# A change to a kernel

A Trainium2 kernel in raw Bass. Each change is traced through the code before it is run; then its result is given, and at the end why.

## The inputs

From the reference program:

~~~python
D_MODEL = 2048
BATCH = 1
SEQ = 256
DEPTH = 2
HEAD_DIM = 128
N_SB_HEADS = D_MODEL // (2 * HEAD_DIM)
N_FOX_HEADS = D_MODEL // (2 * HEAD_DIM)
SB_WIDTH = N_SB_HEADS * HEAD_DIM
FOX_WIDTH = N_FOX_HEADS * HEAD_DIM
IN_WIDTH = 3 * SB_WIDTH + 3 * FOX_WIDTH + N_FOX_HEADS
N_MLA_HEADS = 16
Q_LORA_RANK = 512
KV_LORA_RANK = 512
QK_NOPE_DIM = 128
QK_ROPE_DIM = 64
QK_HEAD_DIM = QK_NOPE_DIM + QK_ROPE_DIM
V_HEAD_DIM = 128
DOWN_WIDTH = Q_LORA_RANK + KV_LORA_RANK + QK_ROPE_DIM
D_FF = 4 * D_MODEL
BLOCK_Q = 128
ROPE_THETA = 10000.0
EPS = 1e-6
FORGET_BIAS_CENTER = 3.0
N_EVEN = (DEPTH + 1) // 2
N_ODD = DEPTH // 2
kernel_name = "hybrid_stickbreak_fox_mla_sqrelu"
_drawn_inputs = setup_inputs
def setup_inputs(seed: int = 0) -> dict:
    key = jax.random.key(seed)
    ks = jax.random.split(key, 24)
    def dense(k, shape, fan_in):
        return jax.random.normal(k, shape, jnp.float32) * (fan_in ** -0.5)
    def gain(k, shape):
        return 1.0 + 0.02 * jax.random.normal(k, shape, jnp.float32)
    x = jax.random.normal(ks[0], (BATCH, SEQ, D_MODEL), jnp.float32)
    offsets = jax.random.randint(ks[1], (BATCH, 1), 0, 2048, dtype=jnp.int32)
    positions = offsets + jnp.arange(SEQ, dtype=jnp.int32)[None, :]
    return {
        "x": x,
        "positions": positions,
        "ln_mix_g": gain(ks[2], (DEPTH, D_MODEL)),
        "ln_mlp_g": gain(ks[3], (DEPTH, D_MODEL)),
        "sf_w_in": dense(ks[4], (N_EVEN, D_MODEL, IN_WIDTH), D_MODEL),
        "sf_b_f": FORGET_BIAS_CENTER + 0.1 * jax.random.normal(ks[5], (N_EVEN, N_FOX_HEADS), jnp.float32),
        "fox_q_g": gain(ks[6], (N_EVEN, HEAD_DIM)),
        "fox_k_g": gain(ks[7], (N_EVEN, HEAD_DIM)),
        "sf_w_o": dense(ks[8], (N_EVEN, SB_WIDTH + FOX_WIDTH, D_MODEL), SB_WIDTH + FOX_WIDTH),
        "mla_w_down": dense(ks[9], (N_ODD, D_MODEL, DOWN_WIDTH), D_MODEL),
        "mla_q_a_g": gain(ks[10], (N_ODD, Q_LORA_RANK)),
        "mla_kv_a_g": gain(ks[11], (N_ODD, KV_LORA_RANK)),
        "mla_w_uq": dense(ks[12], (N_ODD, Q_LORA_RANK, N_MLA_HEADS * QK_HEAD_DIM), Q_LORA_RANK),
        "mla_w_ukv": dense(ks[13], (N_ODD, KV_LORA_RANK, N_MLA_HEADS * (QK_NOPE_DIM + V_HEAD_DIM)), KV_LORA_RANK),
        "mla_q_g": gain(ks[14], (N_ODD, QK_HEAD_DIM)),
        "mla_k_g": gain(ks[15], (N_ODD, QK_HEAD_DIM)),
        "mla_w_o": dense(ks[16], (N_ODD, N_MLA_HEADS * V_HEAD_DIM, D_MODEL), N_MLA_HEADS * V_HEAD_DIM),
        "mlp_w_up": dense(ks[17], (DEPTH, D_MODEL, D_FF), D_MODEL),
        "mlp_w_down": dense(ks[18], (DEPTH, D_FF, D_MODEL), D_FF),
    }
def setup_inputs(seed=0):
    import zlib
    import numpy as np
    out = dict(_drawn_inputs(seed))
    spreads = {}
    factors = {'ln_mix_g': 3.981,
     'sf_b_f': 40.848,
     'fox_q_g': 8.0,
     'fox_k_g': 8.0,
     'mla_q_a_g': 8.0,
     'mla_kv_a_g': 8.0,
     'mla_q_g': 8.0,
     'mla_k_g': 8.0}
    for name, (base, spread) in spreads.items():
        noise = np.random.default_rng([zlib.crc32(name.encode()), seed]).standard_normal(out[name].shape)
        drawn = base * np.exp(spread * noise) if base else spread * noise
        out[name] = __import__('jax').numpy.asarray(drawn.astype(out[name].dtype))
    for name, factor in factors.items():
        out[name] = (out[name] * factor).astype(out[name].dtype)
    return out
~~~

## The kernel

This version passes the check below. Parts that the changes do not touch are left out, as marked.

~~~python
from contextlib import ExitStack
import math
import numpy as np
import concourse.bass as bass
from concourse import mybir
F32 = mybir.dt.float32
F32R = mybir.dt.float32r
I32 = mybir.dt.int32
ALU = mybir.AluOpType
ACT = mybir.ActivationFunctionType
AX_X = mybir.AxisListType.X
P = 128
T = 256
TT = T // P
D = 2048
KT = D // P
HD = 128
NHG = 8
D_FF = 8192
NB = D_FF // D
RANK = 512
NOPE, ROPE = 128, 64
HALF = ROPE // 2
QKD = NOPE + ROPE
EPS = 1e-6
THETA = 10000.0
NEG = -1e30
SB_SCALE = HD ** -0.5
MLA_SCALE = QKD ** -0.5
N = 512
AHEAD = 4
SLOTS = 4
GROUPS = 4
def plan_chunks():
    def full(matrix, col, width=N, k_tiles=KT):
        return [(matrix, 4, 4 * P * l, col, width) for l in range(k_tiles // 4)]
# ... lines 37 to 54 left out
MLP_PIECES = NB * 64
# ... lines 56 to 59 left out
P_END = P_MLP1 + MLP_PIECES
def pieces_of(chunks, start):
    out, n = {}, start
    for _, _, loads in chunks:
        for _, kts, _, _, width in loads:
            out[n] = out[n + 1] = (kts // 2, width)
            n += 2
    return out
SHAPES = {**pieces_of(MIX0, P_MIX0), **pieces_of(MIX1, P_MIX1)}
def shape_of(n):
    return SHAPES.get(n, (2, N))
def chunk_starts(chunks, start):
    out, n = {}, start
    for name, _, loads in chunks:
        out[name] = n
        n += 2 * len(loads)
    return out
AT0, AT1 = chunk_starts(MIX0, P_MIX0), chunk_starts(MIX1, P_MIX1)
ROWS0 = {c[0]: n for n, c in enumerate(x for x in MIX0 if x[1] != "cols")}
ROWS1 = {c[0]: n + len(ROWS0) for n, c in enumerate(x for x in MIX1 if x[1] != "cols")}
UP0, UP1 = 0, 4 * NB
ADDED_WO0, ADDED_MLP0, ADDED_WO1, ADDED_MLP1 = 0, 4, 4 + 4 * NB, 8 + 4 * NB
DOWN_BANK = (4, 6, 0, 2)
GAIN_COL = (0, 32, 16, 48)
NORM_ADDED = (0, ADDED_WO0, ADDED_MLP0 + 4 * (NB - 1), ADDED_WO1)
def rows_bank(no):
    return 2 * ((no if no < len(ROWS0) else no - len(ROWS0)) % 2)
def out_bank(c):
    return 2 * ((c + 1) % 2)
def up_set(c):
    return (c + 1) % 2
def plan_steps():
    plan = {}
    def at(n, *steps):
        plan.setdefault(n, []).extend(steps)
    base = [AT0[f"q{g}"] for g in range(GROUPS)]
    for g in range(GROUPS):
        for e in range(4 if g else 0):
            h = 4 * (g - 1) + e
            for what, j in (("scores", 0), ("probs", 2), ("out", 4)):
                at(base[g] + 6 * e + j, (what, h))
        at(base[g] + 12, ("turn", 4 * g))
        at(base[g] + 14, ("turn", 4 * g + 1))
        at(base[g] + 20, ("turn", 4 * g + 2))
        at(base[g] + 22, ("turn", 4 * g + 3))
    o = AT0["o0"]
    for e in range(4):
        at(o + e + 2, ("probs", 12 + e))
    for e in range(4):
        at(min(o + e + 3, o + 5), ("out", 12 + e))
    for e in range(4):
        at(o + e, ("scores", 12 + e))
    at(2, ("square_x", 0))
    at(4, ("square_x", 1))
    at(5, ("first_r", 0))
    at(6, ("gains", 0))
    at(9, ("angles", 0))
    at(11, ("sines", 0))
    for o in (AT0["o0"], AT1["o0"]):
        for c in range(3):
            at(o + 8 * (c + 1) + 2, ("turn_x", c))
    at(AT1["ckv"] + 2, ("turn_x", 3))
    at(AT1["ckv"] + 4, ("norm_rows", 0))
    at(AT1["cq"] + 3, ("turn_c", 0))
    at(AT1["cq"] + 5, ("turn_c", 1))
    at(AT1["ukv0"], ("turn_c", 2), ("turn_c", 3))
    for g in range(8):
        b = [AT1[f"ukv{g + i}"] if g + i < 8 else AT1["o0"] for i in range(2)]
        k, q, ropes = (16 + 3 * g + i for i in range(3))
        if g < 7:
            at(b[1] + 1, ("turn", k))
            at(b[1] + 2, ("turn", q))
            at(b[1] + 3, ("turn", ropes))
    for g in range(6):
        b = [AT1[f"ukv{g + i}"] if g + i < 8 else AT1["o0"] + 4 * (g + i - 8) for i in range(4)]
        h = 16 + 2 * g
        at(b[2] + 1, ("scores", h))
        at(b[2] + 2, ("scores", h + 1))
        at(b[2] + 3, ("probs", h))
        at(b[3], ("out", h), ("probs", h + 1))
        at(b[3] + 1, ("out", h + 1))
    o = AT1["o0"]
    at(o, ("scores", 28), ("turn", 37))
    at(o + 1, ("turn", 38), ("scores", 29))
    at(o + 2, ("turn", 39), ("probs", 28))
    at(o + 3, ("out", 28), ("probs", 29), ("scores", 30))
    at(o + 4, ("out", 29), ("probs", 30), ("scores", 31))
    at(o + 5, ("probs", 31), ("out", 30), ("out", 31))
    for at_, chunks in ((AT0, MIX0), (AT1, MIX1)):
        for name, kind, loads in chunks:
            if kind == "rows":
                at(at_[name] + 2 * len(loads) - 1, ("rows", name))
            elif kind == "narrow":
                at(at_[name] + 1, ("narrow", name))
                at(at_[name] + 2, ("rows", name))
    for n in (AT0["o0"] - 1, AT0["o0"] + 5, AT1["o0"] - 1, AT1["o0"] + 5):
        at(n, ("split", 0))
    plan[AT1["o0"] - 1].sort(key=lambda step: ("turn", "rows", "probs", "split").index(step[0]))
    for n in [*range(P_MIX0, P_MLP0), *range(P_MIX1, P_MLP1)]:
        if not any(what == "split" for what, _ in plan.get(n, [])):
            plan.setdefault(n, []).insert(0, ("split", 0))
    return plan
STEPS = plan_steps()
def steps_after(n):
    return STEPS.get(n, [])
def build(nc, x, positions, ln_mix_g, ln_mlp_g, sf_w_in, sf_b_f, fox_q_g, fox_k_g, sf_w_o,
          mla_w_down, mla_q_a_g, mla_kv_a_g, mla_w_uq, mla_w_ukv, mla_q_g, mla_k_g, mla_w_o,
          mlp_w_up, mlp_w_down, out):
    matrices = {"w_in": sf_w_in[0], "w_o": sf_w_o[0], "w_down": mla_w_down[0], "w_ukv": mla_w_ukv[0],
                "w_uq": mla_w_uq[0], "mla_w_o": mla_w_o[0]}
    with ExitStack() as ctx:
        def sb(name, shape, dt=F32):
            return ctx.enter_context(nc.sbuf_tensor(name, shape, dt))
        def sem(name):
            return ctx.enter_context(nc.semaphore(name))
        x_tok = sb("x_tok", [P, TT, D])
        h = sb("h", [P, KT, 2, T], F32R)
        a = sb("a", [P, KT, 2, T], F32R)
        raw = sb("raw", [P, SLOTS, 4 * N])
        halves = sb("halves", [P, SLOTS, 2, 2 * N], F32R)
        nat = sb("nat", [P, 2, TT, N])
        mix = sb("mix", [P, 8192])
        heads = sb("heads", [P, 7, 3 * P])
        side = sb("side", [P, 4, P])
        ident = sb("ident", [P, P])
        ones = sb("ones", [P, P])
        tri_ge = sb("tri_ge", [P, P])
        tri_le = sb("tri_le", [P, P])
        ones_gt = sb("ones_gt", [P, 2 * P])
        sb_mask = sb("sb_mask", [P, 3 * P])
        sm_mask = sb("sm_mask", [P, 3 * P])
        gains = sb("gains", [P, 76])
        q_gain = sb("q_gain", [P, 2])
        rope_g = sb("rope_g", [P, 2, ROPE])
        b_f = sb("b_f", [P, NHG])
        fl = sb("fl", [P, 3, TT, NHG])
        log_f = sb("log_f", [P, TT, NHG])
        pos_i = sb("pos_i", [P, TT], I32)
        pos_f = sb("pos_f", [P, TT])
        inv_freq = sb("inv_freq", [P, HALF])
        rope_c = sb("rope_c", [P, 2, TT, ROPE])
        rope_s = sb("rope_s", [P, 2, TT, ROPE])
        kpe_ss = sb("kpe_ss", [P, TT])
        st = sb("st", [P, 4, 8])
        ss_x = sb("ss_x", [P, TT])
        ss_c = sb("ss_c", [P, TT, 4])
        r2_tok = sb("r2_tok", [P, TT])
        r_tok = sb("r_tok", [P, TT])
        mx = sb("mx", [P, 2, 2])
        nmx = sb("nmx", [P, 2, 2])
        row_sum = sb("row_sum", [P, 2, 2])
        row_inv = sb("row_inv", [P, 2, 2])
        qT = mix[:, 0:2048].rearrange("p (b h t) -> p b h t", b=2, h=4)
        kT = mix[:, 2048:4096].rearrange("p (b h t) -> p b h t", b=2, h=4)
        v_tok = mix[:, 4096:6144].rearrange("p (b s n) -> p b s n", b=2, s=TT)
        qT1 = mix[:, 0:1024].rearrange("p (b h t) -> p b h t", b=2, h=2)
        kT1 = mix[:, 1024:2048].rearrange("p (b h t) -> p b h t", b=2, h=2)
        rT1 = mix[:, 2048:3072].rearrange("p (b w t) -> p b w t", b=2, w=2)
        kv_tok = mix[:, 3072:6144].rearrange("p (b s h w n) -> p b s h w n", b=3, s=TT, h=2, w=2)
        q_tok = mix[:, 6144:6912].rearrange("p (s h n) -> p s h n", s=TT, h=2)
        k_tok = mix[:, 6912:7424].rearrange("p (s h n) -> p s h n", s=TT, h=2)
        q_rot = mix[:, 7424:7936].rearrange("p (w s h n) -> p w s h n", w=2, s=TT, h=2)
        k_rot = mix[:, 7936:8192].rearrange("p (s h n) -> p s h n", s=TT, h=2)
        o_buf = nat[:, 1, :, T:2 * T]
        narrow_t = nat[:, 0, 0]
        sq_tok = nat[:, 0].rearrange("p s n -> p (s n)")[:, 0:4 * QKD].rearrange("p (m n) -> p m n", m=4)
        gain_in = nat[0:32, 0, 0, 0:P], nat[0:44, 0, 1, 0:P]
        decay = side[:].rearrange("p (b s) t -> p b s t", b=2)
        kpe = side[:, 0].rearrange("p (s n) -> p s n", s=TT)
        kpe_r = side[:, 1].rearrange("p (s n) -> p s n", s=TT)
        kpe_t = side[:, 2].rearrange("p (s n) -> p s n", s=TT)
        ang = heads[:, 2, 0:2 * TT * HALF].rearrange("p (w s n) -> p w s n", w=2, s=TT)
        trig_n = heads[:, 3, 0:TT * HALF].rearrange("p (s n) -> p s n", s=TT)
        trig = heads[:, 4, 0:2 * TT * HALF].rearrange("p (w s n) -> p w s n", w=2, s=TT)
        s_buf = nat[:, 0].rearrange("p s (k t) -> p (s k) t", t=T)
        y_buf = nat[:, 1].rearrange("p s (k t) -> p (s k) t", t=T)
        zm, e0, sp, w_t = (lambda b: heads[:, b], heads[:, 2], lambda b: heads[:, 3 + b], lambda b: heads[:, 5 + b])
        def out_on_pool(n):
            return 16 <= n < 30
        def latent_tile(k):
            return a[:, 12 + k] if k < 4 else h[:, k]
        psum = ctx.enter_context(nc.psum_tensor("psum", [P, 8, N], F32))
        SCORES, PROBS, OUT, TURN = psum[:, 4], psum[:, 5], psum[:, 6], psum[:, 7]
        raw_loaded = [sem(f"raw_loaded{i}") for i in range(SLOTS)]
        x_loaded = [sem(f"x_loaded{c}") for c in range(4)]
        first_loaded = sem("first_loaded")
        gain0_loaded = sem("gain0_loaded")
        pos_loaded, gains_loaded, vecs_loaded = sem("pos_loaded"), sem("gains_loaded"), sem("vecs_loaded")
        hi_done, lo_done = sem("hi_done"), sem("lo_done")
        pieces_used = sem("pieces_used")
        r_ready = sem("r_ready")
        rows_read, cols_read = sem("rows_read"), sem("cols_read")
        right_read = sem("right_read")
        consts = sem("consts")
        const_step = sem("const_step")
        x_turned, h_hi = sem("x_turned"), sem("h_hi")
        gains_turned, gains_ready = sem("gains_turned"), sem("gains_ready")
        y_done, y_hi = sem("y_done"), sem("y_hi")
        split_done = sem("split_done")
        x_added = sem("x_added")
        sq_done = sem("sq_done")
        rows_stat, rows_ln = sem("rows_stat"), sem("rows_ln")
        squared = sem("squared")
        narrow_out, narrow_done = sem("narrow_out"), sem("narrow_done")
        normed = sem("normed")
        trig_args, trig_done, rope_ready = sem("trig_args"), sem("trig_done"), sem("rope_ready")
        logf_in, logf_abs, logf_ln, logf_ready = sem("logf_in"), sem("logf_abs"), sem("logf_ln"), sem("logf_ready")
        turned, turn_read = sem("turned"), sem("turn_read")
        c_turned, c_hi, c_ready = sem("c_turned"), sem("c_hi"), sem("c_ready")
        q_scaled, q_roped = sem("q_scaled"), sem("q_roped")
        pool_step = sem("pool_step")
        scores_done, scores_read = sem("scores_done"), sem("scores_read")
        decay_ready = sem("decay_ready")
        max_ready = sem("max_ready")
        exp_done = sem("exp_done")
        probs_ready = sem("probs_ready")
        probs_turned, probs_read, probs_t = sem("probs_turned"), sem("probs_read"), sem("probs_t")
        out_done, out_hi, out_ready = sem("out_done"), sem("out_hi"), sem("out_ready")
        out_copied = sem("out_copied")
        rk_ready, k_scaled = sem("rk_ready"), sem("k_scaled")
        act_step, dve_step = sem("act_step"), sem("dve_step")
        x_half, out_stored = sem("x_half"), sem("out_stored")
        block = ctx.enter_context(nc.Block())
        def flat(kts, width):
            return kts * width
        def narrow(n):
            return shape_of(n)[1] in (NHG, ROPE)
        def raw_piece(n):
            kts, width = shape_of(n)
            size = flat(kts, width)
            piece = raw[:, (n // 2) % SLOTS, (n % 2) * size:(n % 2 + 1) * size]
            return piece.rearrange("p (k n) -> p k n", k=kts) if narrow(n) else piece
        def narrow_piece(n):
            kts, width = shape_of(n)
            return halves[:, n % SLOTS].rearrange("p w n -> p (w n)")[:, 0:2 * kts * width]\
                .rearrange("p (k w n) -> p k w n", k=kts, w=2)
        def half_piece(n, which):
            kts, width = shape_of(n)
            if narrow(n):
                return narrow_piece(n)[:, :, which]
            return halves[:, n % SLOTS, which, 0:flat(kts, width)]
        gain_rows = [(ln_mlp_g.rearrange("l (k p) -> (l k) p", p=P), 0, 32),
                     (mla_q_a_g.rearrange("a (k p) -> (a k) p", p=P), 34, 4),
                     (mla_kv_a_g.rearrange("a (k p) -> (a k) p", p=P), 38, 4),
                     (fox_q_g, 32, 1), (fox_k_g, 33, 1), (mla_q_g[:, 0:NOPE], 42, 1), (mla_k_g[:, 0:NOPE], 43, 1)]
        @block.sync
        def _(sp_):
            def free_slot(load, extra=0):
                if load >= SLOTS:
                    sp_.wait_ge(lo_done, 2 * load - 2 * SLOTS + 2 + 2 * extra)
                    if not isinstance(extra, int):
                        sp_.nop()
            def straight(chunks, load):
                for _, _, loads in chunks:
                    for matrix, kts, row, col, width in loads:
                        free_slot(load)
                        dst = raw[:, load % SLOTS, 0:kts * width].rearrange("p (k n) -> p k n", k=kts)
                        src = matrices[matrix][row:row + kts * P, col:col + width].rearrange("(k p) n -> p k n", p=P)
                        if load == 0:
                            sp_.dma_start(dst[:, 0:2], src[:, 0:2]).then_inc(first_loaded, 16)
                            load_x(1)
                            sp_.dma_start(dst[:, 2:4], src[:, 2:4]).then_inc(raw_loaded[0], 16)
                            load_x(2)
                            load_x(3)
                        else:
                            sp_.dma_start(dst, src).then_inc(raw_loaded[load % SLOTS], 16)
                        load += 1
                        if load == 2:
                            for src, first, count in gain_rows:
                                sp_.dma_start(gain_in[1][first:first + count], src).then_inc(gains_loaded, 16)
                            sp_.dma_start(pos_i[:], positions[0].rearrange("(s p) -> p s", p=P),
                                          allow_slow_non_contiguous=True).then_inc(pos_loaded, 16)
                            for dst, src in ((rope_g[:, 0, :], mla_q_g[0, NOPE:QKD]),
                                             (rope_g[:, 1, :], mla_k_g[0, NOPE:QKD]), (b_f[:], sf_b_f[0])):
                                sp_.dma_start(dst, src.partition_broadcast(P)).then_inc(vecs_loaded, 16)
            def mlp(layer, load0):
                w_up, w_down = mlp_w_up[layer], mlp_w_down[layer]
                with sp_.Fori(0, NB) as b:
                    for c in range(8):
                        for l in range(4):
                            load = load0 + 4 * c + l
                            free_slot(load, 32 * b)
                            dst = raw[:, load % SLOTS].rearrange("p (k n) -> p k n", k=4)
                            if c < 4:
                                src = w_up[4 * P * l:4 * P * (l + 1), bass.ds(b * D + c * N, N)]
                            else:
                                src = w_down[bass.ds(b * D + 4 * P * l, 4 * P), (c - 4) * N:(c - 3) * N]
                            sp_.dma_start(dst, src.rearrange("(k p) n -> p k n", p=P))\
                               .then_inc(raw_loaded[load % SLOTS], 16)
            def load_x(c):
                cols = slice(c * N, (c + 1) * N)
                sp_.dma_start(x_tok[:, :, cols], x[0, :, cols].rearrange("(s p) n -> p s n", p=P))\
                   .then_inc(x_loaded[c], 16)
            load_x(0)
            straight(MIX0, 0)
            mlp(0, P_MLP0 // 2)
            straight(MIX1, P_MIX1 // 2)
            mlp(1, P_MLP1 // 2)
            final = ADDED_MLP1 + 4 * (NB - 1)
            for c in range(3):
                cols = slice(c * N, (c + 1) * N)
                sp_.wait_ge(x_added, final + c + 1)
                sp_.dma_start(out[0, :, cols].rearrange("(s p) n -> p s n", p=P), x_tok[:, :, cols])\
                   .then_inc(out_stored, 16)
            sp_.wait_ge(x_half, 1)
            sp_.dma_start(out[0, 0:P, 3 * N:], x_tok[:, 0, 3 * N:]).then_inc(out_stored, 16)
            sp_.wait_ge(x_added, final + 4)
            sp_.dma_start(out[0, P:T, 3 * N:], x_tok[:, 1, 3 * N:]).then_inc(out_stored, 16)
            sp_.wait_ge(out_stored, 80)
        @block.gpsimd
        def _(pool):
            made = [0]
            def own(ins):
                made[0] += 1
                ins.then_inc(const_step, 1)
                pool.wait_ge(const_step, made[0])
            own(pool.memset(ident[:], 0.0))
            pool.affine_select(out=ident[:], in_=ident[:], compare_op=ALU.not_equal, fill=1.0, base=0,
                               pattern=[[-1, P]], channel_multiplier=1).then_inc(consts, 1)
            own(pool.memset(ones[:], 1.0))
            pool.memset(ones_gt[:, 0:P], 1.0)
            own(pool.memset(sb_mask[:], 0.0))
            own(pool.memset(sm_mask[:], 0.0))
            pool.affine_select(out=tri_ge[:], in_=ones[:], compare_op=ALU.is_ge, fill=0.0, base=0,
                               pattern=[[-1, P]], channel_multiplier=1)
            pool.affine_select(out=tri_le[:], in_=ones[:], compare_op=ALU.is_ge, fill=0.0, base=0,
                               pattern=[[1, P]], channel_multiplier=-1)
            pool.affine_select(out=ones_gt[:, P:2 * P], in_=ones[:], compare_op=ALU.is_gt, fill=0.0, base=0,
                               pattern=[[-1, P]], channel_multiplier=1)
            for c in (0, 2 * P):
                pool.affine_select(out=sb_mask[:, c:c + P], in_=sb_mask[:, c:c + P], compare_op=ALU.is_gt,
                                   fill=NEG, base=0, pattern=[[1, P]], channel_multiplier=-1)
                last = pool.affine_select(out=sm_mask[:, c:c + P], in_=sm_mask[:, c:c + P], compare_op=ALU.is_ge,
                                          fill=NEG, base=0, pattern=[[-1, P]], channel_multiplier=1)
            last.then_inc(consts, 1)
            pool.wait_ge(logf_ready, 1)
            for n in range(NHG):
                if n >= 2:
                    pool.wait_ge(scores_done, NHG + n - 1)
                for tt in range(TT):
                    ins = pool.tensor_scalar(decay[:, n % 2, tt], tri_le[:], log_f[:, tt, n:n + 1], None, ALU.mult)
                ins.then_inc(decay_ready, 1)
            pool.wait_ge(rope_ready, 1)
            step = [0]
            def mine(ins):
                step[0] += 1
                ins.then_inc(pool_step, 1)
                pool.wait_ge(pool_step, step[0])
            def split_out(n):
                pool.wait_ge(out_copied, n - 15)
                mine(pool.tensor_copy(a[:, n % KT, 0], o_buf[:, n % 2]))
                pool.tensor_tensor(a[:, n % KT, 1], o_buf[:, n % 2], a[:, n % KT, 0].bitcast(F32), ALU.subtract)\
                    .then_inc(out_ready, 1)
            for g in range(8):
                pool.wait_ge(rk_ready, g + 1)
                rk = st[:, 3, 4:8].rearrange("p (s h) -> p s h", s=TT).unsqueeze(3)
                pool.tensor_tensor(k_tok, kv_tok[:, g % 3, :, :, 0], rk.broadcast_to([P, TT, 2, NOPE]), ALU.mult)\
                    .then_inc(k_scaled, 1)
                if g:
                    pool.wait_ge(turned, 16 + 3 * g)
                pool.tensor_tensor(k_rot, kpe_r.unsqueeze(2).broadcast_to([P, TT, 2, ROPE]),
                                   rk.broadcast_to([P, TT, 2, ROPE]), ALU.mult)
                pool.wait_ge(q_scaled, g + 1)
                for tt in range(TT):
                    q = q_tok[:, tt, :, NOPE:QKD]
                    cs = rope_c[:, 0, tt].unsqueeze(1).broadcast_to([P, 2, ROPE])
                    s1 = rope_s[:, 0, tt, 0:HALF].unsqueeze(1).broadcast_to([P, 2, HALF])
                    s2 = rope_s[:, 0, tt, HALF:ROPE].unsqueeze(1).broadcast_to([P, 2, HALF])
                    pool.tensor_tensor(q_rot[:, 0, tt], q, cs, ALU.mult)
                    pool.tensor_tensor(q_rot[:, 1, tt, :, 0:HALF], q[:, :, HALF:ROPE], s1, ALU.mult)
                    ins = pool.tensor_tensor(q_rot[:, 1, tt, :, HALF:ROPE], q[:, :, 0:HALF], s2, ALU.mult)
                mine(ins)
                pool.tensor_tensor(q_rot[:, 0], q_rot[:, 0], q_rot[:, 1], ALU.add).then_inc(q_roped, 1)
                pool.wait_ge(q_roped, g + 1)
                if g >= 2:
                    split_out(16 + 2 * (g - 2))
                    split_out(16 + 2 * (g - 2) + 1)
            for n in (28, 29):
                split_out(n)
        @block.scalar
        def _(act):
            own_steps = [0]
            def own(ins):
                own_steps[0] += 1
                ins.then_inc(act_step, 1)
                act.wait_ge(act_step, own_steps[0])
            def split_hi(n, extra=0):
                if n == 0:
                    act.wait_ge(first_loaded, 16)
                elif n % 2 == 0 or n == 1:
                    act.wait_ge(raw_loaded[(n // 2) % SLOTS], 16 * (n // 2 // SLOTS + 1) + 16 // (2 * SLOTS) * extra)
                if n >= SLOTS:
                    act.wait_ge(pieces_used, n - SLOTS + 1 + extra)
                nc.scalar.copy(half_piece(n, 0), raw_piece(n)).then_inc(hi_done, 1)
            powers = [0]
            def power(m):
                powers[0] += 1
                act.wait_ge(rows_stat, powers[0])
                own(nc.scalar.activation(st[:, 3, 0:m], st[:, 1, 0:m], ACT.Ln))
                nc.scalar.activation(st[:, 2, 0:m], st[:, 3, 0:m], ACT.Exp, scale=-0.5).then_inc(rows_ln, 1)
            act.dma_start(gain_in[0], ln_mix_g.rearrange("l (k p) -> (l k) p", p=P)).then_inc(gain0_loaded, 16)
            act.preload_act_table_set("natural_log_exp_and_others")
            def square_x(tt):
                for c in range(4):
                    act.wait_ge(x_loaded[c], 16)
                own(nc.scalar.activation(a[:, 8 * tt:8 * tt + 4].rearrange("p k s t -> p (k s t)"), x_tok[:, tt],
                                         ACT.Square, accum_out=ss_x[:, tt:tt + 1]))
            def square_chunk(norm, c):
                act.wait_ge(x_added, NORM_ADDED[norm] + c + 1)
                for tt in range(TT):
                    ins = nc.scalar.activation(nat[:, 0, tt], x_tok[:, tt, c * N:(c + 1) * N], ACT.Square,
                                               accum_out=ss_c[:, tt, c:c + 1])
                ins.then_inc(sq_done, 1)
            def h_rounded(norm, c, bank):
                act.wait_ge(x_turned, 4 * norm + c + 1)
                for i in range(4):
                    k = 4 * c + i
                    col = GAIN_COL[norm] + k
                    ins = nc.scalar.activation(h[:, k, 0], psum[:, bank + i // 2, (i % 2) * T:(i % 2 + 1) * T], ACT.Copy,
                                               scale=gains[:, col:col + 1])
                ins.then_inc(h_hi, 1)
            def turned_x(norm, c, bank):
                act.wait_ge(gains_ready, 2)
                square_chunk(norm, c)
                h_rounded(norm, c, bank)
            act.wait_ge(gains_ready, 1)
            h_rounded(0, 0, 0)
            split_hi(0)
            split_hi(1)
            h_rounded(0, 1, 2)
            split_hi(2)
            split_hi(3)
            h_rounded(0, 2, 4)
            h_rounded(0, 3, 6)
            def evict(dst, src, scale=None):
                if scale is None:
                    return nc.scalar.copy(dst, src)
                return nc.scalar.activation(dst, src, ACT.Copy, scale=scale)
            def square_rows(pairs):
                for src, junk, total, scale in pairs:
                    ins = nc.scalar.activation(junk, src, ACT.Square, accum_out=total,
                                               **({} if scale is None else {"scale": scale}))
                ins.then_inc(squared, 1)
            def narrow_copy(name, last_piece, no):
                act.wait_ge(pieces_used, last_piece + 1)
                width = shape_of(last_piece)[1]
                nc.scalar.copy(narrow_t[0:2 * width], psum[0:2 * width, rows_bank(no)]).then_inc(narrow_out, 1)
            def rows(name, last_piece, no):
                if name in ("f", "kpe"):
                    act.wait_ge(narrow_done, 1 + (name == "kpe"))
                    act.wait_ge(r_ready, 1 + (name == "kpe"))
                    for tt in range(TT):
                        dst, width = (fl[:, 0, tt], NHG) if name == "f" else (kpe[:, tt], ROPE)
                        ins = evict(dst, psum[:, rows_bank(no) + 1, tt * width:(tt + 1) * width], r_tok[:, tt:tt + 1])
                else:
                    ins = wide_rows(name, last_piece, no)
                ins.then_inc(rows_read, 1)
                if name == "uq7":
                    act.wait_ge(rows_read, no + 1)
                    square_rows([(q_tok[:, tt, e], sq_tok[:, 2 * tt + e], st[:, 0, 2 * tt + e:1 + 2 * tt + e], None)
                                 for tt in range(TT) for e in range(2)])
                if name == "f":
                    act.wait_ge(logf_in, 1)
                    own(nc.scalar.activation(fl[:, 2], fl[:, 1], ACT.Abs))
                    own(nc.scalar.activation(fl[:, 0], fl[:, 2], ACT.Exp, scale=-1.0))
                    nc.scalar.activation(fl[:, 2], fl[:, 0], ACT.Ln, bias=1.0).then_inc(logf_ln, 1)
                if name in ("q2", "k2", "q3", "k3"):
                    power(8)
                elif name in ("ckv", "cq"):
                    power(TT)
                elif name[:2] == "uq":
                    power(8)
            def wide_rows(name, last_piece, no):
                act.wait_ge(pieces_used, last_piece + 1)
                act.wait_ge(r_ready, 1 + (no >= len(ROWS0)))
                banks = [psum[:, rows_bank(no) + tt] for tt in range(TT)]
                if name in ("ckv", "cq"):
                    square_rows([(banks[tt], mix[:, 7168 + tt * N:7168 + (tt + 1) * N], st[:, 0, tt:tt + 1],
                                  r_tok[:, tt:tt + 1]) for tt in range(TT)])
                elif name[:3] == "ukv":
                    square_rows([(banks[tt][:, 2 * e * HD:2 * e * HD + NOPE], nat[:, 1, tt, e * NOPE:(e + 1) * NOPE],
                                  st[:, 0, 4 + 2 * tt + e:5 + 2 * tt + e], None) for tt in range(TT) for e in range(2)])
                elif name[:2] == "uq":
                    if int(name[2]):
                        act.wait_ge(turned, 16 + 3 * int(name[2]))
                    if name != "uq7":
                        square_rows([(banks[tt][:, e * QKD:(e + 1) * QKD], sq_tok[:, 2 * tt + e],
                                      st[:, 0, 2 * tt + e:1 + 2 * tt + e], None) for tt in range(TT) for e in range(2)])
                elif name in ("q2", "k2", "q3", "k3"):
                    square_rows([(banks[tt][:, e * HD:(e + 1) * HD], mix[:, 6144 + (4 * tt + e) * HD:6144 + (4 * tt + e + 1) * HD],
                                  st[:, 0, 4 * tt + e:4 * tt + e + 1], r_tok[:, tt:tt + 1]) for tt in range(TT) for e in range(4)])
                for tt in range(TT):
                    r = r_tok[:, tt:tt + 1]
                    if name[0] in "qk":
                        ins = evict(nat[:, "qk".index(name[0]), tt], banks[tt], r)
                    elif name[0] == "v":
                        ins = evict(v_tok[:, int(name[1]) % 2, tt], banks[tt], r)
                    elif name == "ckv":
                        ins = evict(nat[:, 0, tt], banks[tt], r)
                    elif name == "cq":
                        ins = evict(nat[:, 1, tt], banks[tt], r)
                    elif name[:3] == "ukv":
                        ins = evict(kv_tok[:, int(name[3]) % 3, tt].rearrange("p h w n -> p (h w n)"), banks[tt])
                    else:
                        ins = evict(q_tok[:, tt].rearrange("p h n -> p (h n)"), banks[tt][:, 0:2 * QKD])
                return ins
            def turn(t):
                if t < 16:
                    act.wait_ge(turned, t + 1)
                    g, what, half = t // 4, (t % 4) // 2, t % 2
                    dst = (qT, kT)[what][:, g % 2, 2 * half:2 * half + 2]
                    scale = ((SB_SCALE, None), (q_gain[:, 0:1], gains[:, 65:66]))[g // 2][what]
                    evict(dst, TURN.rearrange("p (h t) -> p h t", h=2), scale).then_inc(turn_read, 1)
            def turn_c(n):
                act.wait_ge(c_turned, n + 1)
                for i in range(2):
                    k = 2 * n + i
                    col = (70 if n < 2 else 66) + k % 4
                    ins = nc.scalar.activation(latent_tile(k)[:, 0], psum[:, 7 - n % 2, i * T:(i + 1) * T], ACT.Copy,
                                               scale=gains[:, col:col + 1])
                ins.then_inc(c_hi, 1)
# ... lines 581 to 593 left out
            def probs(n):
                b = n % 2
                if n < NHG:
                    act.wait_ge(probs_read, n + 1)
                    nc.scalar.activation(w_t(b), zm(b), ACT.Exp).then_inc(probs_t, 1)
                else:
                    act.wait_ge(probs_turned, n + 1)
                    nc.scalar.copy(w_t(b), PROBS[:, 0:3 * P]).then_inc(probs_t, 1)
            def head_out(n):
                act.wait_ge(out_done, n + 1)
                if not out_on_pool(n):
                    nc.scalar.copy(a[:, n % KT, 0], OUT[:, 0:T]).then_inc(out_hi, 1)
                else:
                    if n >= 18:
                        act.wait_ge(out_ready, n - 1)
                    nc.scalar.copy(o_buf[:, n % 2], OUT[:, 0:T]).then_inc(out_copied, 1)
            def right_half(set_, end):
                act.wait_ge(pieces_used, end)
                nc.scalar.copy(s_buf, psum[:, 4 * set_:4 * set_ + 4, T:2 * T]).then_inc(right_read, 1)
# ... lines 613 to 662 left out
            def mlp(layer):
                mlp_block(layer, 0, 0)
                with act.Fori(0, NB - 2) as blk:
                    mlp_block(layer, 1, blk)
                mlp_block(layer, NB - 1, 0)
# ... lines 668 to 672 left out
        def _(dve):
            own_steps = [0]
            def own(ins):
                own_steps[0] += 1
                ins.then_inc(dve_step, 1)
                dve.wait_ge(dve_step, own_steps[0])
            v = nc.vector
            def split_lo(n, extra=0):
                dve.wait_ge(hi_done, n + 1 + extra)
                v.tensor_tensor(half_piece(n, 1), raw_piece(n), half_piece(n, 0).bitcast(F32), ALU.subtract)\
                 .then_inc(lo_done, 1)
            stats = [0]
            def power(m, inv_count):
                v.tensor_scalar(st[:, 1, 0:m], st[:, 0, 0:m], inv_count, EPS, ALU.mult, ALU.add).then_inc(rows_stat, 1)
                stats[0] += 1
                dve.wait_ge(rows_stat, stats[0])
                dve.wait_ge(rows_ln, stats[0])
                own(v.tensor_tensor(st[:, 3, 0:m], st[:, 2, 0:m], st[:, 2, 0:m], ALU.mult))
                own(v.tensor_tensor(st[:, 3, 0:m], st[:, 3, 0:m], st[:, 1, 0:m], ALU.mult))
                own(v.tensor_scalar(st[:, 3, 0:m], st[:, 3, 0:m], -0.5, 1.5, ALU.mult, ALU.add))
            def h_split(norm, c, bank):
                dve.wait_ge(h_hi, 4 * norm + c + 1)
                for i in range(4):
                    k = 4 * c + i
                    col = GAIN_COL[norm] + k
                    ins = v.scalar_tensor_tensor(out=h[:, k, 1], in0=psum[:, bank + i // 2, (i % 2) * T:(i % 2 + 1) * T],
                                                 scalar=gains[:, col:col + 1], in1=h[:, k, 0].bitcast(F32),
                                                 op0=ALU.mult, op1=ALU.subtract)
                ins.then_inc(split_done, 1)
            for i in range(HALF):
                v.memset(inv_freq[:, i:i + 1], float(np.float32(THETA ** (-i / HALF))))
            def angles():
# ... lines 705 to 715 left out
                for stride in (4096.0, 1.0):
                    own(v.tensor_scalar(trig_n, ang[:, 0], 1.0 / (2 * math.pi * stride), magic, ALU.mult, ALU.add))
                    own(v.tensor_scalar(trig_n, trig_n, -magic, None, ALU.add))
                    for part in parts:
                        own(v.scalar_tensor_tensor(out=ang[:, 0], in0=trig_n, scalar=-part * stride, in1=ang[:, 0],
                                                   op0=ALU.mult, op1=ALU.add))
                own(v.tensor_scalar(ang[:, 1], ang[:, 0], math.pi / 2, None, ALU.add))
                own(v.tensor_scalar(trig_n, ang[:, 1], math.pi, -2 * math.pi, ALU.is_gt, ALU.mult))
                own(v.tensor_tensor(ang[:, 1], ang[:, 1], trig_n, ALU.add))
                limit = float(np.nextafter(np.float32(math.pi), np.float32(0)))
                v.tensor_scalar(ang, ang, limit, -limit, ALU.min, ALU.max).then_inc(trig_args, 1)
# ... lines 727 to 729 left out
            def other_gains():
                dve.wait_ge(gains_turned, 2)
                own(v.tensor_copy(gains[:, 32:76], psum[:, 7, 0:44]))
                v.tensor_scalar(q_gain[:, 0:1], gains[:, 64:65], SB_SCALE, None, ALU.mult)
                v.tensor_scalar(q_gain[:, 1:2], gains[:, 74:75], MLA_SCALE, None, ALU.mult).then_inc(gains_ready, 1)
# ... lines 735 to 742 left out
            def rope_tables():
                dve.wait_ge(trig_done, 1)
                dve.wait_ge(vecs_loaded, 16 * 3)
                for i, scale in ((0, MLA_SCALE), (1, 1.0)):
                    g1 = rope_g[:, i, 0:HALF].unsqueeze(1).broadcast_to([P, TT, HALF])
                    g2 = rope_g[:, i, HALF:ROPE].unsqueeze(1).broadcast_to([P, TT, HALF])
                    for dst, j, s, g in ((rope_c[:, i, :, 0:HALF], 1, scale, g1), (rope_c[:, i, :, HALF:ROPE], 1, scale, g2),
                                         (rope_s[:, i, :, 0:HALF], 0, -scale, g2), (rope_s[:, i, :, HALF:ROPE], 0, scale, g1)):
                        ins = v.scalar_tensor_tensor(out=dst, in0=trig[:, j], scalar=s, in1=g, op0=ALU.mult, op1=ALU.mult)
                ins.then_inc(rope_ready, 1)
                dve.wait_ge(rope_ready, 1)
            def first_r():
                dve.wait_ge(act_step, 2)
                own(v.tensor_copy(st[:, 0, 0:TT], ss_x[:]))
                power(TT, 1.0 / D)
                v.tensor_tensor(r_tok[:], st[:, 3, 0:TT], st[:, 2, 0:TT], ALU.mult).then_inc(r_ready, 1)
            normed_no = [0]
            def rows(name, no):
                if name == "f":
                    dve.wait_ge(rows_read, no + 1)
                    bias = b_f[:].unsqueeze(1).broadcast_to([P, TT, NHG])
                    v.tensor_tensor(fl[:, 1], fl[:, 0], bias, ALU.add).then_inc(logf_in, 1)
                    dve.wait_ge(logf_in, 1)
                    dve.wait_ge(logf_ln, 1)
# ... lines 767 to 788 left out
                elif name == "kpe":
                    dve.wait_ge(rows_read, no + 1)
                    own(v.tensor_tensor(kpe_t, kpe, kpe, ALU.mult))
                    own(v.tensor_reduce(kpe_ss[:], kpe_t, AX_X, ALU.add))
                    v.tensor_tensor(kpe_r, kpe, rope_c[:, 1], ALU.mult)
                    v.tensor_tensor(kpe_t[:, :, 0:HALF], kpe[:, :, HALF:ROPE], rope_s[:, 1, :, 0:HALF], ALU.mult)
                    own(v.tensor_tensor(kpe_t[:, :, HALF:ROPE], kpe[:, :, 0:HALF], rope_s[:, 1, :, HALF:ROPE], ALU.mult))
                    own(v.tensor_tensor(kpe_r, kpe_r, kpe_t, ALU.add))
                elif name[:2] == "uq":
                    g = int(name[2])
                    q = q_tok.rearrange("p s h n -> p (s h) n")
                    dve.wait_ge(squared, 6 + 2 * g + 2)
                    own(v.tensor_tensor(st[:, 0, 4:8].rearrange("p (s h) -> p s h", s=TT),
                                        st[:, 0, 4:8].rearrange("p (s h) -> p s h", s=TT),
                                        kpe_ss[:].unsqueeze(2).broadcast_to([P, TT, 2]), ALU.add))
                    power(8, 1.0 / QKD)
                    v.tensor_tensor(st[:, 3], st[:, 3], st[:, 2], ALU.mult).then_inc(rk_ready, 1)
# ... lines 806 to 809 left out
            def norm_rows():
                dve.wait_ge(sq_done, 8)
                own(v.tensor_reduce(st[:, 0, 0:TT], ss_c[:], AX_X, ALU.add))
                power(TT, 1.0 / D)
                v.tensor_tensor(r_tok[:], st[:, 3, 0:TT], st[:, 2, 0:TT], ALU.mult).then_inc(r_ready, 1)
            def turn(t):
                dve.wait_ge(turned, t + 1)
                g, what = (t - 16) // 3, (t - 16) % 3
                dst = (kT1, qT1, rT1)[what][:, g % 2]
                src = TURN.rearrange("p (h t) -> p h t", h=2)
                if what == 2:
                    ins = v.tensor_copy(dst, src)
                else:
                    ins = v.tensor_scalar(dst, src, (gains[:, 75:76], q_gain[:, 1:2])[what], None, ALU.mult)
                ins.then_inc(turn_read, 1)
            def turn_c(n):
                dve.wait_ge(c_hi, n + 1)
                for i in range(2):
                    k = 2 * n + i
                    col = (70 if n < 2 else 66) + k % 4
                    tile = latent_tile(k)
                    ins = v.scalar_tensor_tensor(out=tile[:, 1], in0=psum[:, 7 - n % 2, i * T:(i + 1) * T],
                                                 scalar=gains[:, col:col + 1], in1=tile[:, 0].bitcast(F32),
                                                 op0=ALU.mult, op1=ALU.subtract)
                ins.then_inc(c_ready, 1)
            def scores(n, piece):
                b = n % 2
                dve.wait_ge(scores_done, n + 1)
                if n < NHG:
                    v.tensor_tensor(zm(b), SCORES[:, 0:3 * P], sb_mask[:], ALU.add).then_inc(scores_read, 1)
                    dve.wait_ge(scores_read, n + 1)
                    split_lo(piece)
                    dve.wait_ge(exp_done, n + 1)
                    v.scalar_tensor_tensor(out=sp(b), in0=zm(b), scalar=0.0, in1=e0, op0=ALU.max, op1=ALU.add)\
                     .then_inc(probs_ready, 1)
                else:
                    for i, c0, c1 in ((0, 0, P), (1, P, 3 * P)):
                        ins = v.tensor_tensor_reduce(out=zm(b)[:, c0:c1], in0=SCORES[:, c0:c1], in1=sm_mask[:, c0:c1],
                                                     scale=1.0, scalar=-3.0e38, op0=ALU.add, op1=ALU.max,
                                                     accum_out=mx[:, b, i:i + 1])
                    ins.then_inc(scores_read, 1)
# ... lines 851 to 858 left out
            def probs(n):
                if n < NHG:
                    b = n % 2
                    dve.wait_ge(probs_turned, n + 1)
                    v.tensor_tensor(zm(b), zm(b), PROBS[:, 0:3 * P], ALU.subtract).then_inc(probs_read, 1)
            def head_out(n):
                if not out_on_pool(n):
                    dve.wait_ge(out_hi, n + 1 if n < 16 else n - 13)
                    v.tensor_tensor(a[:, n % KT, 1], OUT[:, 0:T], a[:, n % KT, 0].bitcast(F32), ALU.subtract)\
                     .then_inc(out_ready, 1)
            def mixer(chunks, start, rows_no, norm):
                n = start
                for name, kind, loads in chunks:
                    for j in range(2 * len(loads)):
                        fill = any(what == "scores" for what, _ in steps_after(n))
                        if kind == "cols" and j == 2 * len(loads) - 1:
                            c = int(name[1])
                            dve.wait_ge(pieces_used, n + 1)
                            for tt in range(TT):
                                xc = x_tok[:, tt, c * N:(c + 1) * N]
                                ins = v.tensor_tensor(xc, xc, psum[:, out_bank(c) + tt], ALU.add)
                            ins.then_inc(x_added, 1)
                        for what, arg in steps_after(n):
# ... lines 882 to 909 left out
            def inverse_square(layer):
                dve.wait_ge(sq_done, 4 + 8 * layer)
                own(v.tensor_reduce(st[:, 0, 0:TT], ss_c[:], AX_X, ALU.add))
                own(v.tensor_scalar(st[:, 1, 0:TT], st[:, 0, 0:TT], 1.0 / D, EPS, ALU.mult, ALU.add))
                own(v.reciprocal(r2_tok[:], st[:, 1, 0:TT]))
            def mlp_block(layer, b0, blk):
                base = (P_MLP0, P_MLP1)[layer] + 64 * b0
                up0 = (UP0, UP1)[layer] + 4 * b0
                for c in range(4):
# ... lines 919 to 925 left out
                    dve.wait_ge(right_read, up0 + c + 1 + 4 * blk)
                    v.tensor_tensor(s_buf, psum[:, bank:bank + 4, 0:T], s_buf, ALU.add).then_inc(cols_read, 1)
                    dve.wait_ge(cols_read, up0 + c + 1 + 4 * blk)
                    v.scalar_tensor_tensor(out=y_buf, in0=s_buf, scalar=0.0, in1=s_buf, op0=ALU.max,
# ... lines 930 to 934 left out
                for c in range(4):
                    for j in range(8):
                        n = base + 32 + 8 * c + j + AHEAD
                        if j == 7:
                            dve.wait_ge(pieces_used, base + 32 + 8 * c + 8 + 64 * blk)
                            for tt in range(TT):
                                xc = x_tok[:, tt, c * N:(c + 1) * N]
                                ins = v.scalar_tensor_tensor(out=xc, in0=psum[:, DOWN_BANK[c] + tt],
                                                             scalar=r2_tok[:, tt:tt + 1], in1=xc,
                                                             op0=ALU.mult, op1=ALU.add)
                                if layer == 1 and b0 == NB - 1 and c == 3 and tt == 0:
                                    ins.then_inc(x_half, 1)
# ... lines 947 to 951 left out
            def mlp(layer):
                mlp_block(layer, 0, 0)
                with dve.Fori(0, NB - 2) as blk:
                    mlp_block(layer, 1, blk)
                mlp_block(layer, NB - 1, 0)
# ... lines 957 to 977 left out
            def piece_narrow(n, kt0, no):
                for i in range(shape_of(n)[0]):
                    k = kt0 + i
                    w = narrow_piece(n)[:, i].rearrange("p w n -> p (w n)")
                    last = mm(psum[0:w.shape[1], rows_bank(no)], w, h[:, k].rearrange("p s t -> p (s t)"),
                              start=(k == 0), stop=(k == KT - 1))
                return last
            def narrow_back(name, no):
                width = NHG if name == "f" else ROPE
                pe.wait_ge(narrow_out, 1 + (name == "kpe"))
                terms = [(s, w) for s in range(2) for w in range(2)]
                for tt in range(TT):
                    for s, w in terms:
                        ins = mm(psum[:, rows_bank(no) + 1, tt * width:(tt + 1) * width],
                                 narrow_t[0:2 * width, s * T + tt * P:s * T + (tt + 1) * P],
                                 ident[0:2 * width, w * width:(w + 1) * width],
                                 start=((s, w) == terms[0]), stop=((s, w) == terms[-1]))
                ins.then_inc(narrow_done, 1)
# ... lines 996 to 1012 left out
            def turn_x(c, bank):
                for i in range(4):
                    k = 4 * c + i
                    for tt in range(TT):
                        col = (i % 2) * T + tt * P
                        ins = nc.tensor.transpose(psum[:, bank + i // 2, col:col + P],
                                                  x_tok[:, tt, k * P:(k + 1) * P], ident[:])
                ins.then_inc(x_turned, 1)
# ... lines 1021 to 1025 left out
            def other_gains():
                pe.wait_ge(gains_loaded, 16 * len(gain_rows))
                pe.wait_ge(split_done, 4)
                nc.tensor.transpose(psum[:, 7, 0:44], gain_in[1], ident[0:44, 0:44]).then_inc(gains_turned, 1)
# ... lines 1030 to 1050 left out
            def turn_c(n):
                pe.wait_ge(normed, 5 + n // 2)
                if n >= 2:
                    pe.wait_ge(c_ready, n - 1)
                w = nat[:, n // 2]
                for i in range(2):
                    for tt in range(TT):
                        k = 2 * (n % 2) + i
                        ins = nc.tensor.transpose(psum[:, 7 - n % 2, i * T + tt * P:i * T + (tt + 1) * P],
                                                  w[:, tt, k * P:(k + 1) * P], ident[:])
                ins.then_inc(c_turned, 1)
# ... lines 1062 to 1206 left out
            def mlp(layer):
                mlp_block(layer, 0, 0)
                with pe.Fori(0, NB - 2) as blk:
                    mlp_block(layer, 1, blk)
                mlp_block(layer, NB - 1, 0)
# ... lines 1212 to 1216 left out
_INS = ["x", "positions", "ln_mix_g", "ln_mlp_g", "sf_w_in", "sf_b_f", "fox_q_g", "fox_k_g", "sf_w_o",
        "mla_w_down", "mla_q_a_g", "mla_kv_a_g", "mla_w_uq", "mla_w_ukv", "mla_q_g", "mla_k_g",
        "mla_w_o", "mlp_w_up", "mlp_w_down"]
def kernel(**inputs):
# ... lines 1221 to 1226 left out
    for name in _INS:
        arr = _np.ascontiguousarray(inputs[name])
        arrays[f"in_{name}"] = arr
        args.append(nc.dram_tensor(f"in_{name}", arr.shape, _mybir.dt.from_np(arr.dtype), kind="ExternalInput").ap())
    out = nc.dram_tensor("out_x", (1, T, D), F32, kind="ExternalOutput").ap()
# ... lines 1232 to 1235 left out
~~~

## The check

Each version is built for the chip and then run in the instruction-level simulator with its race detector on. The run must end, and the outputs must be finite and agree with the reference within bounds. A version can fail by a data race, a semaphore race, a deadlock, NaN or inf, wrong values, a read of memory that it has not written, or a refusal by the build. The simulator fills memory that was never written with NaN and refuses most reads of bytes that still belong to an earlier tile.

## Change 1, to the kernel above

~~~diff
--- before.py
+++ after.py
@@ -251,6 +251,7 @@
         rows_read, cols_read = sem("rows_read"), sem("cols_read")
         right_read = sem("right_read")
         consts = sem("consts")
+        consts2 = sem("consts2")
         const_step = sem("const_step")
         x_turned, h_hi = sem("x_turned"), sem("h_hi")
         gains_turned, gains_ready = sem("gains_turned"), sem("gains_ready")
@@ -392,6 +393,9 @@
                 last = pool.affine_select(out=sm_mask[:, c:c + P], in_=sm_mask[:, c:c + P], compare_op=ALU.is_ge,
                                           fill=NEG, base=0, pattern=[[-1, P]], channel_multiplier=1)
             last.then_inc(consts, 1)
+            acc_loaded = consts2
+            pool.dma_start(side[:].rearrange("p a b -> p (a b)"), x[0, 0:P, 0:512], accum_op=ALU.add).then_inc(consts2, 16)
+            pool.wait_ge(consts2, 16)
             pool.wait_ge(logf_ready, 1)
             for n in range(NHG):
                 if n >= 2:
~~~

### Trace

1. Hunk 1 adds the semaphore `consts2`. Hunk 2, in the `gpsimd` block after `last.then_inc(consts, 1)`, adds three lines. The first is an alias `acc_loaded = consts2`. The second is a DMA with `accum_op=ALU.add` from `x[0, 0:P, 0:512]` into all of `side`, incrementing `consts2` by 16. The third is `pool.wait_ge(consts2, 16)`. The buffer touched is `side`; no PSUM bank, loop or existing semaphore changes.

2. `consts2`: its only increment is the DMA's 16 and its only wait is for 16. Can another increment meet it? The name is new and only these lines use it. One DMA is in flight on it, so 16 means every part has landed, as the Trainium skill's DMA page says. `acc_loaded` is a Python name that no printed line reads. The semaphore list grows by one.

3. Deadlock: the new wait stands before `pool.wait_ge(logf_ready, 1)`. The DMA depends on no other engine, and both `consts` increments are issued before it, so the engines waiting on `consts` are not held. The Pool queue is blocked only until the DMA lands. That closes the hang question.

4. Legality: is the transfer one that Pool may issue? `side` is `[P, 4, P]` F32, and the rearrange gives `[128, 512]`. The source slice is `[128, 512]`, declared from `x` as fp32, with last dim contiguous. Shapes and dtypes agree, so there is no cast. Accumulate during DMA is allowed only on SWDGE (GpSimd), per the same skill page, and this is `pool.dma_start`. Dim 0 steps the partitions and 512 elements fill exactly one row of `side`, so nothing runs out of bounds. No SBUF is added.

5. Other accesses to `side`: is anything concurrent? `decay = side[:].rearrange("p (b s) t -> p b s t", b=2)` is written by Pool after the wait on `consts2` and on `logf_ready`. `kpe`, `kpe_r` and `kpe_t` are slices 0 to 2 of `side`; `kpe` is written by ScalarE in `rows` for "kpe", which comes in the second layer's mixer, after the decay heads. `decay_ready` increments follow the DMA in Pool's stream, so a TensorE reader of decay comes later too. The DMA also reads `x` in DRAM alongside `load_x(0)`, which reads it as well; two reads do not conflict. No race shows among the printed accesses.

6. What does the accumulate read? A plain load would only write `side`, but the skill's DMA page states that an accumulating DMA reads its destination and writes it later. So all 4 * 128 = 512 fp32 words on each of 128 partitions are read by this instruction. Who wrote them first? Pool's stream before the DMA has `memset(ident[:], 0.0)`, `memset(ones[:], 1.0)`, `memset(ones_gt[:, 0:P], 1.0)`, `memset(sb_mask[:], 0.0)`, `memset(sm_mask[:], 0.0)`, and the `affine_select` calls into `ident`, `tri_ge`, `tri_le`, `ones_gt`, `sb_mask` and `sm_mask`. None names `side`, `decay` or `kpe`.

7. Could another engine have written it, in the lines left out? Pool's stream before the DMA is fully printed and waits only on `const_step`, which only Pool increments. No write by another engine could therefore be ordered ahead of the DMA. The first printed writer is the decay `tensor_scalar`, at n = 0 into `decay[:, 0, tt]`, after the DMA. The destination therefore still holds the fill of NaN when the accumulate reads it: NaN + x = NaN.

8. Does the NaN spread? n = 0 writes `side` slices 0 and 1, and n = 1 writes slices 2 and 3, so both buffers are wholly overwritten before a decay reader is released. n = 7 writes slices 2 and 3 again. `kpe`, `kpe_r` and `kpe_t` are likewise written before use. The NaN would not reach the output; the fault is the accumulate's own read.

9. Weighing: semaphore, hang, legality and ordering all close. The one fault is certain on every schedule and is met early: `accum_op=ALU.add` reads `side` before anything has written it. The forecast is a refusal for reading unwritten memory. The remaining doubt is whether the simulator inspects the destination operand of an accumulating DMA; if it does not, the overwrites in step 8 would hide the fault. It might instead report it as NaN on the way.

Verdict before the run: it reads memory that it has not written, or goes out of bounds (chance of passing: 14 in 100).

### Result

The version read memory that it had not written, or went out of bounds.

~~~text
RuntimeError: Attempt to read data for sbuf tensor side (id: 14) accessed memory that's uninitialized
~~~

## Trying a fix

Steps 6 and 7 found it: the message's `side` (id: 14) is the destination that `accum_op=ALU.add` reads while unwritten. A repair that keeps the accumulate must supply a completed write of all `[P, 4, P]` words before the DMA; a Pool `memset` through `own` does this.

~~~diff
--- before.py
+++ after.py
@@ -395,4 +395,5 @@
             last.then_inc(consts, 1)
             acc_loaded = consts2
+            own(pool.memset(side[:], 0.0))
             pool.dma_start(side[:].rearrange("p a b -> p (a b)"), x[0, 0:P, 0:512], accum_op=ALU.add).then_inc(consts2, 16)
             pool.wait_ge(consts2, 16)
~~~

The `memset` covers all 512 words per partition, and `own` makes Pool wait for its `const_step` increment before the DMA is issued. That count becomes 5, and no other printed line waits on it. The sum is then finite, and the decay writes follow the wait on `consts2`. The remaining risk is a second fault behind the first, such as an ordering objection about `side` in a left-out line; none shows in the printed ones. Chance of passing: 94 in 100.

The patched version passed the check.

The run confirms that the accumulate passes once `side` is initialized; the patched version was not run on a chip. The patch cures the fault: the `memset` defines every destination word, and the wait in `own` is needed because Pool would otherwise issue the DMA without knowing that the write had finished. No part of the change is given up. The sum's values are not tested, since printed lines overwrite them.

## Why change 1 failed

The deciding rule is the one that step 6 cites: an accumulating DMA reads its destination and writes it later, so the destination needs a completed write first. Before the change, the first printed access to `side` was the `decay` multiply, which only writes it, so no initial contents were needed.

On a chip the sum would hold leftovers plus `x`, but the printed code never uses that sum. The objection is the checker's only, as far as printed lines show; TensorE's reads of `decay` are left out.

The trace in hindsight. The forecast was right, and by the true cause. Steps 6 and 7 decided it, and both hold. Step 8 is false on one point, since the `decay_ready` increment for n = 0 comes before n = 1 writes slices 2 and 3, so each buffer is overwritten before its own increment, not both before the first. The result settles the doubt in step 9 for this DMA: the simulator does inspect its destination `side`, and it refuses the read instead of carrying a NaN onward. That the sum is overwritten before use rests partly on left-out TensorE lines; the message neither confirms nor denies it. The trace named no second fault, and the patched version's pass shows none behind the first.

To carry over. When a DMA with `accum_op` is added, treat its destination as an input: find a completed write of every destination byte ordered before the DMA, even if the result is overwritten later.
